# A change to a kernel

A Trainium2 kernel in raw Bass. Each change is traced through the code before it is run; then its result is given, and at the end why.

## The inputs

From the reference program:

~~~python
D_MODEL = 1024
BATCH = 1
SEQ = 256
DEPTH = 1
CHUNK = 64
HEAD_DIM = 64
N_HEADS_A = 8
N_HEADS_B = 8
D_A = N_HEADS_A * HEAD_DIM
D_B = N_HEADS_B * HEAD_DIM
D_MIX = D_A + D_B
N_LEFT_CHUNKS = 8
BAND_CHUNKS = N_LEFT_CHUNKS + 1
REL_CLIP = 128
Q_BLOCK = 128
D_FF = 2816
CONV_WIDTH = 3
LN_EPS = 1e-5
DEEPNORM_ALPHA = (2.0 * DEPTH) ** 0.25
DEEPNORM_BETA = (8.0 * DEPTH) ** -0.25
PROJ_COLS = 3 * D_A + N_HEADS_A + 3 * D_B
SPLITS = (D_A, 2 * D_A, 3 * D_A, 3 * D_A + N_HEADS_A,
          3 * D_A + N_HEADS_A + D_B, 3 * D_A + N_HEADS_A + 2 * D_B)
DEPTH_2 = 2
RET_HEADS = 4
RET_DK = 256
RET_DV = 512
RET_CHUNK = 128
MLA_HEADS = 8
MLA_NOPE = 128
MLA_ROPE = 64
MLA_V = 128
MLA_Q_RANK = 256
MLA_KV_RANK = 256
ATTN_Q_BLOCK = 128
MOBA_HEADS = 16
MOBA_DH = D_MODEL // MOBA_HEADS
MOBA_BLOCK = 256
MOBA_TOPK = 3
MOBA_Q_CHUNK = 32
ROPE_THETA = 10000.0
RMS_EPS = 1e-6
NEG = -1e30
DN_ALPHA = (2.0 * DEPTH_2) ** 0.25
DN_BETA = (8.0 * DEPTH_2) ** -0.25
N_ODD = DEPTH_2 // 2
def setup_inputs(seed=0):
    out = dict(first_inputs(seed))
    for name, value in second_inputs(seed + 1).items():
        if name != "x":
            out[name + "_2"] = value
    return out
def setup_inputs(seed=0):
    import zlib
    import numpy as np
    out = dict(_drawn_inputs(seed))
    spreads = {}
    factors = {'rel_bias': 3.554,
     'conv_b': 6.068,
     'ln2_b': 2.72,
     'q_norm_even_2': 8.0,
     'w_uq_even_2': 2.99,
     'kv_norm_even_2': 8.0}
    for name, (base, spread) in spreads.items():
        noise = np.random.default_rng([zlib.crc32(name.encode()), seed]).standard_normal(out[name].shape)
        drawn = base * np.exp(spread * noise) if base else spread * noise
        out[name] = __import__('jax').numpy.asarray(drawn.astype(out[name].dtype))
    for name, factor in factors.items():
        out[name] = (out[name] * factor).astype(out[name].dtype)
    return out
~~~

## The kernel

This version passes the check below. Parts that the changes do not touch are left out, as marked.

~~~python
from contextlib import ExitStack
import numpy as np
import concourse.bass as bass
from concourse import mybir
ALU = mybir.AluOpType
ACT = mybir.ActivationFunctionType
AX_X = mybir.AxisListType.X
F32 = mybir.dt.float32
F32R = mybir.dt.float32r
I32 = mybir.dt.int32
P = 128
S = 256
NT = S // P
D = 1024
KT = D // P
DFF = 2816
FT = DFF // P
PIECE = 1024
RING = 6
RAW = 5
AHEAD = 4
LATE = 4
TURN_WAIT = 4
NEG = -1e30
LN_EPS = 1e-5
RMS_EPS = 1e-6
ALPHA1 = 2.0 ** 0.25
ALPHA2 = 4.0 ** 0.25
HD = 64
SCALE_64 = HD ** -0.5
SCALE_MLA = 192 ** -0.5
MAGIC = 12582912.0
TWO_PI = 6.283185307179586
PI_HALF = 1.5707963267948966
PI_SAFE = 3.1415925
# ... lines 36 to 38 left out
QA, KA, VA, FA, QB, KB, VB = 0, 512, 1024, 1536, 1544, 2056, 2568
RQ, RK, RV, RG, MQ, MKV, MKR, MG = 0, 1024, 2048, 4096, 6144, 6400, 6656, 6720
def chunks():
    out = []
    def add(name, kind, n_units, src, tiles, who, evac, pick, **kw):
        out.append(dict(name=name, kind=kind, n=n_units, src=src, tiles=tiles, who=who, evac=evac, pick=pick, **kw))
    k8 = list(range(KT))
    def cols(c0, n):
        return list(range(c0, c0 + n))
    def feat(name, c0, s, half):
        add(f"{name}{half}", "F", 2, "X", k8, "act", ("copy_feat", name[0], s, half),
            ("w_in", None, cols(c0 + 256 * half, 256)))
# ... lines 51 to 67 left out
    add("mqkv", "C", 8, "X", k8, "dve", ("rms",),
        ("w_in_even", None, cols(MQ, 256) + cols(MKR, 32) + cols(MKV, 256) + cols(MKR + 32, 32)))
    def mla(half):
        add(f"mg{half}", "A", 4, "X", k8, "dve", ("gate", 0), ("w_in_even", None, cols(MG + 512 * half, 512)),
            after_job=16 + 4 * half)
        heads = range(4 * half, 4 * half + 4)
        add(f"mlaq{half}", "Q1", 2, "S", [20, 21], "dve", ("mla_q", half),
            ("w_uq_even", [0, 1], [c for h in heads for c in cols(192 * h, 128)]
             + [c for h in heads for c in cols(192 * h + 128, 64)]), after_job=16 + 4 * half)
        add(f"mlakv{half}", "Q2", 2, "S", [22, 23], "act", ("mla_kv", half),
            ("w_ukv_even", [0, 1], [c for h in heads for c in cols(256 * h, 128)]
             + [c for h in heads for c in cols(256 * h + 128, 128)]), after_job=16 + 4 * half)
    def ret_qk(pair):
        for name, c0 in (("k", RK), ("q", RQ)):
            add(f"r{name}{pair}", "A", 4, "X", k8, "dve", ("rope", name, 1 - pair, 256),
                ("w_in_even", None, [c0 + 256 * h + c for h in (2 * pair, 2 * pair + 1) for c in even_perm]),
                after_job=24 * pair)
    def ret_vg(r):
        s = 1 - r % 2
        add(f"rv{r}", "A", 4, "X", k8, "act", ("copy_tok", s), ("w_in_even", None, cols(RV + 512 * r, 512)),
            after_ret=max(r - 1, 0), after_job=24 if r == 1 else 0)
        add(f"rg{r}", "A", 4, "X", k8, "dve", ("gate", s), ("w_in_even", None, cols(RG + 512 * r, 512)),
            after_ret=max(r - 1, 0), after_job=24 if r == 1 else 0)
# ... lines 91 to 99 left out
    for half in (0, 1):
        s = 1 - half
        for name, c0 in (("k", 1024), ("q", 0)):
            add(f"m{name}{half}", "A", 4, "X", k8, "dve", ("rope", name, s, 64), ("w_in_odd", None, cols(c0 + 512 * half, 512)),
                after_ret=4, by_token=(name, half) == ("k", 0))
        add(f"mv{half}", "A", 4, "X", k8, "act", ("copy_tok", s), ("w_in_odd", None, cols(2048 + 512 * half, 512)),
# ... lines 106 to 108 left out
    add("out3", "B", 8, "S", k8, "dve", ("norm", 3), ("w_out_odd", k8, None))
    width = dict(F=1, A=2, B=4, C=4, Q1=4, Q2=4)
    at, held, n_act, n_dve, u = 0, [None] * 4, 0, 0, 0
    for c, ch in enumerate(out):
        w = width[ch["kind"]]
        at = (at + w - 1) // w * w % 4
        ch["bank"], ch["before"] = at, {b: held[b] for b in range(at, at + w) if held[b] is not None}
        for b in range(at, at + w):
            held[b] = c
        at = (at + w) % 4
        ch["u0"] = u
        u += ch["n"]
        if ch["who"] == "act":
            n_act += 1
        else:
            n_dve += 1
        ch["count"] = n_act if ch["who"] == "act" else n_dve
    return out
CH = chunks()
BY = {ch["name"]: i for i, ch in enumerate(CH)}
PIECES = [(c, i) for c, ch in enumerate(CH) for i in range(ch["n"])]
NU = len(PIECES)
def piece_size(u):
    c, i = PIECES[u]
    return 576 if CH[c]["kind"] == "C" else 512 if (CH[c]["kind"], i) == ("Q1", 1) else PIECE
JOBS = []
for h in range(8):
    JOBS.append(dict(kind="fox", s=0, h=h, needs=["vA", "f", f"kA{h // 4}", f"qA{h // 4}"]))
for h in range(8):
    JOBS.append(dict(kind="band", s=1, h=h, needs=["vB", f"kB{h // 4}", f"qB{h // 4}"]))
for h in range(8):
    JOBS.append(dict(kind="mla", s=0, h=h % 4, needs=[f"mlaq{h // 4}", f"mlakv{h // 4}", f"mg{h // 4}"]))
for h in range(16):
    JOBS.append(dict(kind="moba", s=1 - h // 8, h=h % 8, needs=[f"m{x}{h // 8}" for x in ("k", "q", "v", "gt")]))
for j, job in enumerate(JOBS):
    job["dv"] = 128 if job["kind"] == "mla" else 64
TJ = []
def new_t(src, dst, split, bank, needs, tiles=1):
    TJ.append(dict(src=src, dst=dst, split=split, bank=bank, needs=needs, tiles=tiles))
    return len(TJ) - 1
def plan():
    order, given, pending, deferred = [], set(), [], []
    state = dict(hi=0, lo=0, wait=0)
    def emit(step, *gives):
        order.append(step)
        given.update(gives)
    def background():
        if pending and pending[0][0] <= given:
            _, steps, gives = pending.pop(0)
            for st in steps:
                emit(st)
            given.update(gives)
    def require(names):
        while not names <= given:
            if deferred and not pending[0][0] <= given:
                flush_turns()
            need, steps, gives = pending.pop(0)
            assert need <= given, (names - given, need - given)
            for st in steps:
                emit(st)
            given.update(gives)
    def split_to(u, parts=("hi", "lo")):
        for part in parts:
            while state[part] < min(u, NU):
                emit((f"split_{part}", state[part]))
                state[part] += 1
    def flush_turns():
        while deferred:
            rope_turns()
    def evacuate(c):
        name, kind = CH[c]["name"], CH[c]["evac"][0]
        if kind in ("rope", "mla_q", "rms"):
            flush_turns()
        emit(("evac", c))
        if kind in ("rope", "mla_q"):
            deferred.append((name, 0))
            state["wait"] = TURN_WAIT
        else:
            given.add(name)
    def run(name, rate, needs=lambda i: set(), early=0, between=(), tail=()):
        c = BY[name]
        ch = CH[c]
# ... lines 191 to 196 left out
        for x, half in enumerate(halves):
            i, part = half[:2]
            u = ch["u0"] + i
            require(needs(i))
            if early and half == (0, 1):
                for st in between:
                    emit(st)
            emit(("mm", ch["u0"] + i) + half[1:])
            if late and i == n - 1 and part == 0:
                emit(("norm_first", ch["evac"][1]))
            if late and half == (n - 1, 1, 0):
                for q in range(2):
                    emit(("norm_rest", ch["evac"][1], 0, q))
                emit(("norm_half", ch["evac"][1]))
            if late and i >= n - late:
                split_to(ch["u0"] + n - late + RING)
            elif i < early:
# ... lines 214 to 219 left out
                split_to(u + AHEAD + 1)
            if deferred:
                state["wait"] -= 1
                if state["wait"] <= 0:
                    rope_turns()
            if x == len(halves) - 1:
                for st in tail:
                    emit(st)
                evacuate(c)
            for _ in range(rate):
                background()
    def rope_turns():
        name, i = deferred.pop()
        kind = CH[BY[name]]["evac"]
        dst = ("attn", kind[1], kind[2]) if kind[0] == "rope" else ("qpe",)
        emit(("turn", new_t(("rot", i), dst + (i,), False, 3, BY[name], 2)))
        if kind[0] == "rope" and i == 0:
            deferred.append((name, 2))
        else:
            given.add(name)
    def attention(jobs):
        n = len(jobs)
        for i in range(n + 3):
            steps, need, gives = [], set(), set()
            if i < n:
                need = set(JOBS[jobs[i]]["needs"])
                steps.append(("scores", jobs[i]))
            if i >= 3:
                j = jobs[i - 3]
                job = JOBS[j]
                per = P // job["dv"]
                if (j + 1) % per == 0:
                    tile = (j % 16 if job["kind"] in ("fox", "band") else j - 16 if job["kind"] == "mla" else j - 24) // per
                    steps.append(("turn", new_t(("y", j), ("S", tile), True, (jobs[0] + i + 1) % 2, j)))
                    gives.add(f"{'L1' if j < 16 else 'L2' if j < 24 else 'L3'}y{tile}")
            if i < n:
                steps.append(("soft", jobs[i]))
            pending.append((need, steps, gives))
            steps = []
            if 1 <= i <= n:
                steps += [("pt", jobs[i - 1])]
            if 2 <= i <= n + 1:
                steps += [("pv", jobs[i - 2])]
            if steps:
                pending.append((set(), steps, set()))
    def retention(r):
        s = set([f"rk{r // 2}", f"rq{r // 2}"])
        pending.append((s, [("ret_s", r)], set()))
        pending.append((s | {f"rv{r}", f"rg{r}"}, [("ret_o", r)], set()))
        pending.extend((set(), [], set()) for _ in range(3))
        for i in (0, 2):
            t = new_t(("ry", r, i), ("S", 8 + 4 * r + i), True, 3 if i == 0 else 0, r, 2)
            pending.append((set(), [("turn", t)], {f"L2y{8 + 4 * r + i}", f"L2y{9 + 4 * r + i}"}))
    def turn_x(base, t):
        return [("turn", new_t(("x", t, q), ("X", t, q), True, 2 * t + q, base)) for q in range(2)]
    def norm_second(l, u):
        split_to(u)
        emit(("norm_rest", l, 1, 0))
        emit(("norm_rest", l, 1, 1))
        return turn_x(l + 1, 1)
    emit(("load", "start"))
    for st in turn_x(0, 0) + turn_x(0, 1):
# ... lines 282 to 293 left out
    emit(("load", "ln", 0))
    run("out1", 1, lambda i: {f"L1y{i}"}, tail=turn_x(1, 0))
    for st in norm_second(0, 0):
        emit(st)
# ... lines 298 to 312 left out
    for i in (0, 2):
        emit(("turn", new_t(("mn", i), ("S", 20 + i), True, 3, 0, 2)))
    for name in ("mlaq0", "mlakv0"):
        run(name, 0)
# ... lines 317 to 339 left out
    run("rv3", 1)
    run("rg3", 1)
    emit(("load", "ln", 2))
    run("out2", 1, lambda i: {f"L2y{i}"}, tail=turn_x(3, 0))
    rest = norm_second(2, CH[BY["mk0"]]["u0"] + 3)
    run("mk0", 0, early=3, between=rest)
    for name in ("mq0", "mv0", "mgt0"):
        run(name, 0)
    attention(range(24, 32))
    for name in ("mk1", "mq1", "mv1", "mgt1"):
        run(name, 1)
    attention(range(32, 40))
    emit(("load", "ln", 3))
    run("out3", 1, lambda i: {f"L3y{i}"})
    for q in range(2):
        emit(("norm_rest", 3, 1, q))
    emit(("store",))
    assert not pending, pending
    return order
ORDER = plan()
assert [s[1] for s in ORDER if s[0] == "evac"] == list(range(len(CH)))
RANK = {n: i for i, n in enumerate(s[1] for s in ORDER if s[0] == "turn")}
SPLITS = [s[1] for s in ORDER if s[0] == "turn" and TJ[s[1]]["split"]]
SPLIT_RANK = {n: i for i, n in enumerate(SPLITS)}
BANKS = dict(scores=lambda n: [n % 2], pt=lambda n: [2], pv=lambda n: [3], turn=lambda n: [TJ[n]["bank"]],
             ret_s=lambda n: [0], ret_o=lambda n: [1, 2])
BANK_BEFORE = {}
_last = {}
for _s in ORDER:
    if _s[0] in BANKS:
        _banks = BANKS[_s[0]](_s[-1])
        BANK_BEFORE[_s] = sorted({_last[b] for b in _banks if b in _last})
        _last.update({b: _s for b in _banks})
FILLED = {}
_seen = {}
for _s in ORDER:
    if _s[0] == "turn":
        d = TJ[_s[1]]["dst"]
        if d[0] == "S":
            for _i in range(TJ[_s[1]]["tiles"]):
                _seen[("S", d[1] + _i)] = _s[1]
        elif d[0] == "X":
            _seen[d] = _s[1]
        else:
            _seen[d[:3] if d[0] == "attn" else d[:1]] = _s[1]
    elif _s[0] in ("mm", "scores", "ret_s"):
        FILLED[_s] = dict(_seen)
Y_TURN = {TJ[n]["src"][1]: n for n in RANK if TJ[n]["src"][0] == "y"}
_tiles = sorted(Y_TURN)
Y_SLOT = {j: i % 2 for i, j in enumerate(_tiles)}
Y_BEFORE = {}
for _i, _j in enumerate(_tiles):
    for _k in range(_j - P // JOBS[_j]["dv"] + 1, _j + 1):
        Y_SLOT[_k] = _i % 2
        if _i >= 2:
            Y_BEFORE[_k] = Y_TURN[_tiles[_i - 2]]
ROT_READ, _r = {}, None
for _s in ORDER:
    if _s[0] == "turn" and TJ[_s[1]]["src"][0] in ("rot", "mn", "kpe"):
        _r = _s[1]
    elif _s[0] == "evac":
        ROT_READ[_s[1]] = _r
RET_TURN = {r: max((n for n in RANK if TJ[n]["src"][:2] == ("ry", r)), key=RANK.get) for r in range(4)}
CONST = {}
_at = 0
for _name, _n in (("ident", P), ("causal", 3 * P), ("band", P), ("cumA", 4), ("cumB", 4),
                  ("inv64", 32), ("inv256", 128)):
    CONST[_name] = (_at, _at + _n)
    _at += _n
NCONST = _at
def constants():
    c = np.zeros((P, NCONST), np.float32)
    def put(name, a):
        c[:, CONST[name][0]:CONST[name][1]] = a
# ... lines 414 to 426 left out
def decay_table():
    g = 1.0 - 2.0 ** (-5.0 - np.arange(4, dtype=np.float64))
    d = np.arange(S)[None, :] - np.arange(P)[:, None]
    t = np.where(d[None] >= 0, g[:, None, None] ** np.maximum(d, 0)[None], 0.0) / 16.0
    return np.ascontiguousarray(t.transpose(1, 0, 2)).astype(np.float32)
def build(nc, t):
    with ExitStack() as ctx:
        def sb(name, shape, dt=F32):
            return ctx.enter_context(nc.sbuf_tensor(name, shape, dt))
        def sem(name):
            return ctx.enter_context(nc.semaphore(name))
# ... lines 438 to 448 left out
        qT = [sb(f"qT{s}", [P, 4, S]) for s in (0, 1)]
        kT = [sb(f"kT{s}", [P, 4, S]) for s in (0, 1)]
        vv = [sb(f"v{s}", [P, NT, 512]) for s in (0, 1)]
        gate = sb("gate", [P, 2, NT, 512])
        qpeT = sb("qpeT", [P, 2, S])
        kpeT = sb("kpeT", [P, 1, S])
# ... lines 455 to 464 left out
        cumA = rot[:, 0, :].rearrange("p (g s) -> p g s", g=2)
        cumB = rot[:, 1, :].rearrange("p (g s) -> p g s", g=2)
        acc = ctx.enter_context(nc.psum_tensor("acc", [P, 4, 512], F32))
        job = ctx.enter_context(nc.psum_tensor("job", [P, 4, 512], F32))
        fox = rtmp[:, :, :].rearrange("p t (a s) -> p (t a) s", a=2)
# ... lines 470 to 492 left out
        def const(name):
            a, b = CONST[name]
            return cst[:, a:b]
# ... lines 496 to 499 left out
        t_ready, t_hi, t_lo = sem("t_ready"), sem("t_hi"), sem("t_lo")
        sc_ready, max_done, exp_done = sem("sc_ready"), sem("max_done"), sem("exp_done")
# ... lines 502 to 524 left out
        ROT = [c for c, ch in enumerate(CH) if ch["evac"][0] in ("rope", "rms", "mla_q")]
        ROPES = [c for c in ROT if CH[c]["evac"][0] != "rms"]
        GATE = [c for c, ch in enumerate(CH) if ch["evac"][0] == "gate"]
        POW = []
        for s_ in ORDER:
            if s_[0] == "norm_first":
                POW.append(("norm", s_[1], 0))
            elif s_[0] == "evac" and CH[s_[1]]["evac"][0] == "norm":
                POW.append(("norm", CH[s_[1]]["evac"][1], 1))
            elif s_[0] == "evac" and CH[s_[1]]["evac"][0] == "rms":
                POW.append(("rms",))
            elif s_[0] == "ret_o":
                POW.append(("ret", s_[1]))
        def chunk_waits(eng, c, banks):
            waits = {}
            for b in banks:
                if b not in CH[c]["before"]:
                    continue
                old = CH[CH[c]["before"][b]]
                kind = old["evac"][0]
                if b < 2 and kind == "norm":
                    waits[pow_in] = POW.index(("norm", old["evac"][1], 0)) + 1
                elif b < 2 and kind == "mla_q":
                    waits[qn_copied] = 1 + old["evac"][1]
                elif b < 2 and kind == "mla_kv":
                    waits[kn_copied] = 1 + old["evac"][1]
                elif b < 2 and kind == "rms":
                    waits[raw_copied] = 1
                else:
                    who = evac_act if old["who"] == "act" else evac_dve
                    waits[who] = max(waits.get(who, 0), old["count"])
            for who, n in waits.items():
                eng.wait_ge(who, n)
        def wait_chunk_evac(eng, name):
            ch = CH[BY[name]]
            eng.wait_ge(evac_act if ch["who"] == "act" else evac_dve, ch["count"])
        def after_waits(eng, ch):
            if ch.get("after_job"):
                eng.wait_ge(y_done, ch["after_job"])
            if ch.get("after_ret"):
                eng.wait_ge(ry_done, ch["after_ret"])
        def place(n):
            return job[:, TJ[n]["bank"], :]
        def bank_free(eng, step):
            for before in BANK_BEFORE[step]:
                kind, n = before[0], before[-1]
                if kind == "scores":
                    eng.wait_ge(max_done, n + 1)
                elif kind == "pt":
                    eng.wait_ge(pt_copied, n + 1)
                elif kind == "pv":
                    eng.wait_ge(y_done, n + 1)
                elif kind == "ret_s":
                    eng.wait_ge(rp_done, n + 1)
                elif kind == "ret_o":
                    eng.wait_ge(ry_done, n + 1)
                elif TJ[n]["split"]:
                    eng.wait_ge(t_lo, SPLIT_RANK[n] + 1)
                else:
                    eng.wait_ge(t_hi, RANK[n] + 1)
        @block.sync
        def _(sp):
            def load_piece(u):
                n = piece_size(u)
                if u >= RAW:
                    sp.wait_ge(lo_done, u - RAW + 1)
                sp.dma_start(raw[:, u % RAW, 0:n], t["w"][u, :, 0:n]).then_inc(landed[u % RAW], 16)
            for step in ORDER:
                if step == ("load", "start"):
                    sp.dma_start(ident, t["const"][:, 0:P]).then_inc(ident_in, 16)
                    for i in range(2 * NT):
                        tt, q = divmod(i, 2)
# ... lines 597 to 616 left out
            sp.wait_ge(stored, 16 * 2 * NT)
        @block.tensor
        def _(pe):
            def three(out, a_hi, a_lo, b_hi, b_lo, start, stop):
                nc.tensor.matmul(out, a_hi, b_hi, start=start, stop=False)
                nc.tensor.matmul(out, a_hi, b_lo, start=False, stop=False)
                return nc.tensor.matmul(out, a_lo, b_hi, start=False, stop=stop)
            def wait_operand(step, ch, keys):
                seen = FILLED[step]
                if ch["name"] == "down":
                    pe.wait_ge(h_lo, max(k[1] for k in keys) + 1)
                else:
                    pe.wait_ge(t_lo, max(SPLIT_RANK[seen[k]] for k in keys) + 1)
            def mm(step):
                u, part, whole = step[1], step[2], len(step) == 3
# ... lines 632 to 635 left out
                kind, b0, tiles = ch["kind"], ch["bank"], ch["tiles"]
                if kind in ("Q1", "Q2"):
                    if part == 0:
                        chunk_waits(pe, c, (2 * i, 2 * i + 1))
                elif i == 0 and kind in ("B", "C"):
                    chunk_waits(pe, c, (2 * part, 2 * part + 1))
                elif i == 0 and ch.get("by_token"):
                    chunk_waits(pe, c, (b0 + part,))
                elif i == 0 and part == 0:
                    chunk_waits(pe, c, range(b0, b0 + (2 if kind == "A" else 1)))
                if part == 0:
                    pe.wait_ge(lo_done, u + 1)
                last = None
                if kind == "F":
                    wait_operand(step, ch, [("X", tt, part) for tt in range(NT)])
                    for k in range(4 * part, 4 * part + 4):
                        w = slice(k * P, (k + 1) * P)
                        last = three(acc[:, b0, i * S:(i + 1) * S], wh[:, w], wl[:, w], hi[:, k, :], lo[:, k, :],
                                     k == 0, k == KT - 1)
                elif ch.get("by_token"):
                    tt = part
                    wait_operand(step, ch, [("X", tt, 2 * i // 4)])
                    for e in range(2):
                        x = 2 * i + e
                        w = slice(e * 512, (e + 1) * 512)
                        last = three(acc[:, b0 + tt, :], hi[:, x, tt * P:(tt + 1) * P], lo[:, x, tt * P:(tt + 1) * P],
                                     wh[:, w], wl[:, w], x == 0, x == len(tiles) - 1)
                elif kind == "A":
                    x = 2 * i + part
                    k = tiles[x]
                    wait_operand(step, ch, [("X", tt, k // 4) for tt in range(NT)])
                    w = slice(part * 512, (part + 1) * 512)
                    for tt in range(NT):
                        last = three(acc[:, b0 + tt, :], hi[:, k, tt * P:(tt + 1) * P], lo[:, k, tt * P:(tt + 1) * P],
                                     wh[:, w], wl[:, w], x == 0, x == len(tiles) - 1)
                elif kind in ("B", "C"):
                    k, tt = tiles[i], part
                    wait_operand(step, ch, [("X", tt, k // 4)] if ch["src"] == "X" else [("S", k)])
                    n = 512 if kind == "B" else 288
                    for nn in range(2) if whole else [step[3]]:
                        w = slice(nn * n, (nn + 1) * n)
                        last = three(acc[:, b0 + tt * 2 + nn, 0:n], hi[:, k, tt * P:(tt + 1) * P],
                                     lo[:, k, tt * P:(tt + 1) * P], wh[:, w], wl[:, w], i == 0, i == len(tiles) - 1)
                    if kind == "B" and part == 0 and i == ch["n"] - 1:
                        last.then_inc(first_done, 1)
                    if not whole and step[3] == 0 and i == ch["n"] - 1:
                        last.then_inc(half_done, 1)
                elif i == 0:
                    wait_operand(step, ch, [("S", k) for k in tiles])
                    for f in (2 * part, 2 * part + 1):
                        for x, k in enumerate(tiles):
                            w = slice(x * 512 + f * P, x * 512 + f * P + P)
                            last = three(acc[:, b0 + f // 2, (f % 2) * S:(f % 2 + 1) * S], wh[:, w], wl[:, w],
                                         hi[:, k, :], lo[:, k, :], x == 0, x == 1)
                else:
                    n = 256 if kind == "Q1" else 512
                    for x, k in enumerate(tiles):
                        w = slice(x * n, x * n + n)
                        last = three(acc[:, b0 + 2 + part, 0:n], hi[:, k, part * P:(part + 1) * P],
                                     lo[:, k, part * P:(part + 1) * P], wh[:, w], wl[:, w], x == 0, x == 1)
                if part == 1 and (whole or step[3] == 1):
                    last.then_inc(w_used, 1)
            def scores(step):
                j = step[1]
                jb = JOBS[j]
                s, h = jb["s"], jb["h"]
                for name in jb["needs"]:
                    if CH[BY[name]]["evac"][0] not in ("gate", "rope", "forget"):
                        wait_chunk_evac(pe, name)
                bank_free(pe, step)
                out = job[:, j % 2, :]
                blocks = [(out[:, 0:P], 0, P), (out[:, P:3 * P], 1, S)]
                seen = FILLED[step]
                if jb["kind"] in ("mla", "moba"):
                    keys = [("qpe",), ("kpe",)] if jb["kind"] == "mla" else [("attn", "q", s), ("attn", "k", s)]
                    pe.wait_ge(t_hi, max(RANK[seen[k]] for k in keys) + 1)
                for dst, tt, nk in blocks:
                    q = slice(tt * P, (tt + 1) * P)
                    if jb["kind"] == "mla":
                        lo_p = 64 * (h % 2)
                        nc.tensor.matmul(dst, qT[s][:, h, q], kT[s][:, h, 0:nk], start=True, stop=False)
                        last = nc.tensor.matmul(dst, qpeT[lo_p:lo_p + 64, h // 2, q], kpeT[lo_p:lo_p + 64, 0, 0:nk],
                                                start=False, stop=True)
                    else:
                        lo_p = 64 * (h % 2)
                        fox = jb["kind"] == "fox"
                        last = nc.tensor.matmul(dst, qT[s][lo_p:lo_p + 64, h // 2, q], kT[s][lo_p:lo_p + 64, h // 2, 0:nk],
                                                start=True, stop=not fox)
                        if fox:
                            wait_chunk_evac(pe, "f")
                            r = 32 * (h % 4)
                            last = nc.tensor.matmul(dst, cumA[r:r + 4, h // 4, q], cumB[r:r + 4, h // 4, 0:nk],
                                                    start=False, stop=True)
                last.then_inc(sc_ready, 1)
            def pt(step):
                j = step[1]
                pe.wait_ge(exp_done, j + 1)
                bank_free(pe, step)
                for b in range(3):
                    last = nc.tensor.transpose(job[:, 2, b * P:(b + 1) * P], pr[:, j % 2, b * P:(b + 1) * P], ident)
                last.then_inc(pt_ready, 1)
            def pv(step):
                j = step[1]
                jb = JOBS[j]
                s, h, dv = jb["s"], jb["h"], jb["dv"]
                pe.wait_ge(pt_copied, j + 1)
                bank_free(pe, step)
                b = ptb[:, j % 2, :]
                v = slice(h * dv, (h + 1) * dv)
                nc.tensor.matmul(job[:, 3, 0:dv], b[:, 0:P], vv[s][:, 0, v], start=True, stop=True)
                nc.tensor.matmul(job[:, 3, P:P + dv], b[:, P:2 * P], vv[s][:, 0, v], start=True, stop=False)
                nc.tensor.matmul(job[:, 3, P:P + dv], b[:, 2 * P:3 * P], vv[s][:, 1, v], start=False, stop=True)\
                    .then_inc(o_ready, 1)
            def turn(step):
                n = step[1]
                tj = TJ[n]
                kind = tj["src"][0]
                bank_free(pe, step)
                out = place(n)
                if kind == "x":
                    _, tt, q = tj["src"]
                    if tj["needs"] == 0:
                        pe.wait_ge(x_in[2 * tt + q], 16)
                        pe.wait_ge(ident_in, 16)
                    else:
                        pe.wait_ge(x_ready, 2 * NT * (tj["needs"] - 1) + 2 * tt + q + 1)
                    for i in range(4):
                        k = 4 * q + i
                        last = nc.tensor.transpose(out[:, i * P:(i + 1) * P], res[:, tt, k * P:(k + 1) * P], ident)
                else:
                    for tt in range(NT):
                        if kind == "rot":
                            pe.wait_ge(rot_ready, NT * ROT.index(tj["needs"]) + tt + 1)
                            src = rot[:, tt, tj["src"][1] * P:]
                        elif kind == "kpe":
                            pe.wait_ge(rot_ready, NT * ROT.index(BY["mqkv"]) + tt + 1)
                            src = ryb[:, tt, 0:P]
                        elif kind == "mn":
                            pe.wait_ge(mn_ready, tt + 1)
                            src = rot[:, tt, tj["src"][1] * P:]
                        elif kind == "y":
                            pe.wait_ge(y_done, tj["src"][1] + 1)
                            src = yb[:, Y_SLOT[tj["src"][1]], tt, :]
                        else:
                            pe.wait_ge(ry_done, tj["src"][1] + 1)
                            src = ryb[:, tt, tj["src"][2] * P:]
                        for i in range(tj["tiles"]):
# ... lines 783 to 785 left out
            def ret_s(step):
                r = step[1]
                s = 1 - r // 2
                seen = FILLED[step]
                pe.wait_ge(t_hi, max(RANK[seen[("attn", "q", s)]], RANK[seen[("attn", "k", s)]]) + 1)
                bank_free(pe, step)
                b = 2 * (r % 2)
# ... lines 793 to 798 left out
            def ret_o(step):
                r = step[1]
                s = 1 - r % 2
                wait_chunk_evac(pe, f"rv{r}")
                pe.wait_ge(rp_done, r + 1)
                bank_free(pe, step)
                b = ptb[:, r % 2, :]
                nc.tensor.matmul(job[:, 1, :], b[:, 0:P], vv[s][:, 0, :], start=True, stop=True)
                nc.tensor.matmul(job[:, 2, :], b[:, P:2 * P], vv[s][:, 0, :], start=True, stop=False)
                nc.tensor.matmul(job[:, 2, :], b[:, 2 * P:3 * P], vv[s][:, 1, :], start=False, stop=True)\
                    .then_inc(ro_ready, 1)
            for step in ORDER:
# ... lines 811 to 822 left out
                elif step[0] == "ret_o":
                    ret_o(step)
        def wait_acc(eng, c):
            eng.wait_ge(w_used, CH[c]["u0"] + CH[c]["n"])
        def t_dest(n):
            tj = TJ[n]
# ... lines 829 to 844 left out
        def _(act):
            def split(u):
                n = piece_size(u)
                act.wait_ge(landed[u % RAW], 16 * (u // RAW + 1))
                if u >= RING:
                    act.wait_ge(w_used, u - RING + 1)
                nc.scalar.activation(w_hi[:, u % RING, 0:n], raw[:, u % RAW, 0:n], ACT.Copy).then_inc(hi_done, 1)
            def turn(n):
                hi, _, src = t_dest(n)
                act.wait_ge(t_ready, RANK[n] + 1)
                nc.scalar.activation(hi, src, ACT.Copy).then_inc(t_hi, 1)
            def evac(c):
                ch = CH[c]
# ... lines 858 to 896 left out
                elif kind == "forget":
                    act.wait_ge(z_ready, 1)
                    for i, (a, f, kw) in enumerate(((0, ACT.Abs, {}), (1, ACT.Exp, dict(scale=-1.0)),
                                                    (1, ACT.Ln, dict(bias=1.0)))):
                        nc.scalar.activation(fox[:, 1, :], fox[:, a, :], f, **kw).then_inc(ln_ready, 1)
                        act.wait_ge(ln_ready, i + 1)
                elif kind == "conv":
# ... lines 904 to 913 left out
            def soft(j):
                act.wait_ge(max_done, j + 1)
                if j >= 3:
                    act.wait_ge(y_done, j - 2)
                b = j % 2
                nc.scalar.activation(pr[:, b, 0:P], pr[:, b, 0:P], ACT.Exp, bias=neg_max[:, b, 0:1],
                                     accum_out=rsum[:, j % 3, 0:1])
                nc.scalar.activation(pr[:, b, P:3 * P], pr[:, b, P:3 * P], ACT.Exp, bias=neg_max[:, b, 1:2],
                                     accum_out=rsum[:, j % 3, 1:2]).then_inc(exp_done, 1)
            def pt(j):
                act.wait_ge(pt_ready, j + 1)
                if j >= 2:
                    act.wait_ge(o_ready, j - 1)
                if j in (24, 25):
                    act.wait_ge(ro_ready, 4)
                nc.scalar.activation(ptb[:, j % 2, :], job[:, 2, 0:3 * P], ACT.Copy).then_inc(pt_copied, 1)
            def gelu(j):
                act.wait_ge(evac_dve, CH[BY[f"up{j}"]]["count"])
                nc.scalar.activation(gel[j % 2], conv[j % 2][:, 1, :], ACT.Gelu_apprx_tanh).then_inc(gelu_done, 1)
            def h_split(j):
                act.wait_ge(h_done, j + 1)
                nc.scalar.activation(S_hi[:, j, :], hh[j % 2], ACT.Copy).then_inc(h_hi, 1)
# ... lines 936 to 957 left out
        def _(dve):
            chained = [0]
            def link(ins):
                chained[0] += 1
                ins.then_inc(dve_chain, 1)
                dve.wait_ge(dve_chain, chained[0])
            def split(u):
                n = piece_size(u)
                dve.wait_ge(hi_done, u + 1)
                if u >= RING:
                    dve.wait_ge(w_used, u - RING + 1)
                nc.vector.tensor_tensor(w_lo[:, u % RING, 0:n], raw[:, u % RAW, 0:n],
                                        w_hi[:, u % RING, 0:n].bitcast(F32), ALU.subtract).then_inc(lo_done, 1)
            def turn(n):
                if TJ[n]["split"]:
                    hi, lo, src = t_dest(n)
                    dve.wait_ge(t_hi, RANK[n] + 1)
                    nc.vector.tensor_tensor(lo, src, hi.bitcast(F32), ALU.subtract).then_inc(t_lo, 1)
            def rope(c):
                ch = CH[c]
# ... lines 978 to 1004 left out
            def evac(c):
# ... lines 1006 to 1039 left out
                elif kind == "forget":
                    dve.wait_ge(bf_in, 16)
                    nc.vector.tensor_scalar(fox[:, 0, :], acc[:, b0, 0:S], bforget, None, ALU.add).then_inc(z_ready, 1)
                    dve.wait_ge(z_ready, 1)
                    dve.wait_ge(ln_ready, 3)
# ... lines 1045 to 1065 left out
            def soft(j):
                jb = JOBS[j]
                b = j % 2
                dve.wait_ge(sc_ready, j + 1)
                if j >= 2:
                    dve.wait_ge(pt_ready, j - 1)
# ... lines 1072 to 1086 left out
                nc.vector.tensor_reduce(neg_max[:, b, 1:2], pr[:, b, P:3 * P], AX_X, ALU.max, negate=True)\
                    .then_inc(max_done, 1)
            def pv(j):
                jb = JOBS[j]
                b, dv, h = j % 3, jb["dv"], jb["h"]
# ... lines 1092 to 1104 left out
                if gated:
                    wait_chunk_evac(dve, [n for n in jb["needs"] if n.startswith("mg")][0])
                for tt in range(NT):
                    o = yb[:, slot, tt, (j % per) * dv:(j % per + 1) * dv]
# ... lines 1109 to 1115 left out
            def h_split(j):
                dve.wait_ge(h_hi, j + 1)
                nc.vector.tensor_tensor(S_lo[:, j, :], hh[j % 2], S_hi[:, j, :].bitcast(F32), ALU.subtract).then_inc(h_lo, 1)
# ... lines 1119 to 1134 left out
            def norm_sum(c, tt, q):
                ch = CH[c]
                last = nc.vector.scalar_tensor_tensor(
                    res[:, tt, q * 512:(q + 1) * 512], res[:, tt, q * 512:(q + 1) * 512],
                    ALPHA1 if ch["evac"][1] < 2 else ALPHA2, acc[:, ch["bank"] + 2 * tt + q, :], ALU.mult, ALU.add)
                if (tt, q) == (1, 1):
                    last.then_inc(evac_dve, 1)
                    dve.wait_ge(evac_dve, ch["count"])
                else:
                    link(last)
                return nc.vector.bn_stats(stats[:, tt, q, :], res[:, tt, q * 512:(q + 1) * 512])
            def norm_variance(tt):
                link(nc.vector.bn_aggr(mv[:, tt, :], stats[:, tt, :, :]))
                nc.vector.tensor_scalar(rstd_in[:, tt:tt + 1], mv[:, tt, 1:2], LN_EPS, None, ALU.add).then_inc(pow_in, 1)
            def norm_first(c):
                dve.wait_ge(first_done, CH[c]["evac"][1] + 1)
                norm_sum(c, 0, 0)
                link(norm_sum(c, 0, 1))
                norm_variance(0)
            def norm_half(c):
                dve.wait_ge(half_done, CH[c]["evac"][1] + 1)
                link(norm_sum(c, 1, 0))
            def norm_last(c):
                link(norm_sum(c, 1, 1))
                norm_variance(1)
            def norm_rest(l, tt, q):
                v = slice(q * 512, (q + 1) * 512)
                dve.wait_ge(ln_g_in, 16 * (l + 1))
                link(nc.vector.scalar_tensor_tensor(res[:, tt, v], res[:, tt, v], mv[:, tt, 0:1], gb[:, 1, v],
                                                    ALU.subtract, ALU.mult))
                dve.wait_ge(ln_b_in, 16 * (l + 1))
                dve.wait_ge(pow_done, POW.index(("norm", l, tt)) + 1)
                nc.vector.scalar_tensor_tensor(res[:, tt, v], res[:, tt, v], rstd[:, tt:tt + 1], gb[:, 0, v],
                                               ALU.mult, ALU.add).then_inc(x_ready, 1)
            def ret_s(r):
                dve.wait_ge(rs_ready, r + 1)
                dve.wait_ge(o_ready, 24)
                if r >= 2:
                    dve.wait_ge(ro_ready, r - 1)
                if r == 0:
                    dve.wait_ge(even_in, 16)
                nc.vector.tensor_tensor(ptb[:, r % 2, 0:S], job[:, 0, 0:S], decay[:, r, :], ALU.mult)
                nc.vector.tensor_tensor(ptb[:, r % 2, S:S + P], job[:, 0, S:S + P], decay[:, r, 0:P], ALU.mult)\
                    .then_inc(rp_done, 1)
# ... lines 1179 to 1222 left out
        def _(pool):
            nc.gpsimd.memset(half_neg, -0.5).then_inc(pool_chain, 1)
            nc.gpsimd.memset(fox[:, 3, :], 1.0).then_inc(half_ready, 1)
            pool.wait_ge(pool_chain, 1)
            def power(key, a, b):
                i = POW.index(key)
                pool.wait_ge(pow_in, i + 1)
                nc.gpsimd.tensor_tensor(rstd[:, a:b], rstd_in[:, a:b], half_neg[:, 0:b - a], ALU.pow).then_inc(pow_done, 1)
# ... lines 1231 to 1252 left out
            for step in ORDER:
# ... lines 1254 to 1264 left out
                elif step[0] == "ret_o":
                    power(("ret", step[1]), 0, 2)
                elif step[0] == "gelu":
                    j = step[1]
                    pool.wait_ge(gelu_done, j + 1)
                    if j >= 2:
                        pool.wait_ge(h_lo, j - 1)
                    nc.gpsimd.tensor_tensor(hh[j % 2], conv[j % 2][:, 0, :], gel[j % 2], ALU.mult).then_inc(h_done, 1)
                elif step[0] == "load" and step[1] == "ln":
                    l = step[2]
                    pool.wait_ge(*((max_done, 16), (x_ready, 2 * NT), (ry_done, 3), (y_done, 32))[l])
                    pool.dma_start(gb[:, 1, :], t["ln_gain"][l].partition_broadcast(P)).then_inc(ln_g_in, 16)
                    pool.wait_ge(*((max_done, 16), (x_ready, 2 * NT), (ry_done, 4), (y_done, 40))[l])
                    pool.dma_start(gb[:, 0, :], t["ln_bias"][l].partition_broadcast(P)).then_inc(ln_b_in, 16)
                elif step == ("load", "even"):
                    pool.wait_ge(y_done, 16)
                    pool.dma_start(rgain, t["rms_gain"].partition_broadcast(P)).then_inc(rg_in, 16)
def lay_out(inputs):
    a = {k: np.asarray(v) for k, v in inputs.items()}
    w = np.zeros((NU, P, PIECE), np.float32)
    forget = np.zeros((D, P), np.float32)
    b_forget = np.zeros((P, 1), np.float32)
    for h in range(8):
        for r in (0, 1):
            at = 32 * (h % 4) + 2 * (h // 4) + r
            forget[:, at] = a["w_in"][0][:, FA + h]
            b_forget[at, 0] = a["b_forget"][0][h]
    for u, (c, i) in enumerate(PIECES):
        ch = CH[c]
        name, rows, cols = ch["pick"]
        key = name if name in ("w_in", "w_out", "w_up", "w_down") else name + "_2"
        m = forget if ch["name"] == "f" else a[key][0]
        m = m if cols is None else m[:, cols]
        m = m.reshape(m.shape[0] // P, P, -1)
        if rows is not None:
            m = m[rows]
        kind = ch["kind"]
        if kind == "F":
            block = m[:, :, i * P:(i + 1) * P]
        elif kind == "A":
            block = m[2 * i:2 * i + 2]
        elif kind in ("B", "C"):
            block = m[i:i + 1]
        else:
            block = m[:, :, 0:512] if i == 0 else m[:, :, 512:]
        block = block.transpose(1, 0, 2).reshape(P, -1)
        assert block.shape[1] == piece_size(u)
        w[u, :, 0:block.shape[1]] = block
    at = np.minimum(P + np.arange(P)[:, None] - np.arange(S)[None, :], 128) + 128
    cw = np.concatenate([a["conv_w"][0], a["conv_b"]], 0)
    return {
        "w": w,
        "const": constants(),
        "decay": decay_table(),
        "x": a["x"],
        "b_forget": b_forget,
        "bias": a["rel_bias"][0][:, at].transpose(1, 0, 2),
        "conv": cw.reshape(4, 2, FT, P).transpose(3, 0, 1, 2),
        "positions_2": a["positions_2"].reshape(NT, P).T,
# ... lines 1324 to 1327 left out
def kernel(**inputs):
    import concourse.bacc as _bacc
    from concourse.bass_utils import run_bass_kernel_spmd as _run
    nc = _bacc.Bacc("TRN2", target_bir_lowering=False, num_devices=1)
    arrays, t = {}, {}
    for name, a in lay_out(inputs).items():
        a = np.ascontiguousarray(a)
        arrays[f"in_{name}"] = a
        t[name] = nc.dram_tensor(f"in_{name}", a.shape, mybir.dt.from_np(a.dtype), kind="ExternalInput").ap()
    t["out"] = nc.dram_tensor("out_0", (1, S, D), F32, kind="ExternalOutput").ap()
    build(nc, t)
    r = _run(nc, [arrays], core_ids=[0])
    return r.results[0]["out_0"]
~~~

## The check

Each version is built for the chip and then run in the instruction-level simulator with its race detector on. The run must end, and the outputs must be finite and agree with the reference within bounds. A version can fail by a data race, a semaphore race, a deadlock, NaN or inf, wrong values, a read of memory that it has not written, or a refusal by the build. The simulator fills memory that was never written with NaN and refuses most reads of bytes that still belong to an earlier tile.

## Change 1, to the kernel above

~~~diff
--- before.py
+++ after.py
@@ -142,6 +142,8 @@
     JOBS.append(dict(kind="moba", s=1 - h // 8, h=h % 8, needs=[f"m{x}{h // 8}" for x in ("k", "q", "v", "gt")]))
 for j, job in enumerate(JOBS):
     job["dv"] = 128 if job["kind"] == "mla" else 64
+def cum_row(h):
+    return 64 * (h % 2) + 32 * (h // 2 % 2)
 TJ = []
 def new_t(src, dst, split, bank, needs, tiles=1):
     TJ.append(dict(src=src, dst=dst, split=split, bank=bank, needs=needs, tiles=tiles))
@@ -241,8 +243,8 @@
         n = len(jobs)
         for i in range(n + 3):
             steps, need, gives = [], set(), set()
-            if i < n:
-                need = set(JOBS[jobs[i]]["needs"])
+            if i < n and i % 2 == 0:
+                need = set(JOBS[jobs[i]]["needs"] + JOBS[jobs[i + 1]]["needs"])
                 steps.append(("scores", jobs[i]))
             if i >= 3:
                 j = jobs[i - 3]
@@ -250,7 +252,7 @@
                 per = P // job["dv"]
                 if (j + 1) % per == 0:
                     tile = (j % 16 if job["kind"] in ("fox", "band") else j - 16 if job["kind"] == "mla" else j - 24) // per
-                    steps.append(("turn", new_t(("y", j), ("S", tile), True, (jobs[0] + i + 1) % 2, j)))
+                    steps.append(("turn", new_t(("y", j), ("S", tile), True, 3, j)))
                     gives.add(f"{'L1' if j < 16 else 'L2' if j < 24 else 'L3'}y{tile}")
             if i < n:
                 steps.append(("soft", jobs[i]))
@@ -361,7 +363,7 @@
 RANK = {n: i for i, n in enumerate(s[1] for s in ORDER if s[0] == "turn")}
 SPLITS = [s[1] for s in ORDER if s[0] == "turn" and TJ[s[1]]["split"]]
 SPLIT_RANK = {n: i for i, n in enumerate(SPLITS)}
-BANKS = dict(scores=lambda n: [n % 2], pt=lambda n: [2], pv=lambda n: [3], turn=lambda n: [TJ[n]["bank"]],
+BANKS = dict(scores=lambda n: [0, 1], pt=lambda n: [2], pv=lambda n: [3], turn=lambda n: [TJ[n]["bank"]],
              ret_s=lambda n: [0], ret_o=lambda n: [1, 2])
 BANK_BEFORE = {}
 _last = {}
@@ -569,7 +571,7 @@
             for before in BANK_BEFORE[step]:
                 kind, n = before[0], before[-1]
                 if kind == "scores":
-                    eng.wait_ge(max_done, n + 1)
+                    eng.wait_ge(max_done, n + 2)
                 elif kind == "pt":
                     eng.wait_ge(pt_copied, n + 1)
                 elif kind == "pv":
@@ -697,36 +699,40 @@
                     last.then_inc(w_used, 1)
             def scores(step):
                 j = step[1]
-                jb = JOBS[j]
-                s, h = jb["s"], jb["h"]
-                for name in jb["needs"]:
+                pair = (j, j + 1)
+                s, kind = JOBS[j]["s"], JOBS[j]["kind"]
+                for name in JOBS[j]["needs"] + JOBS[j + 1]["needs"]:
                     if CH[BY[name]]["evac"][0] not in ("gate", "rope", "forget"):
                         wait_chunk_evac(pe, name)
+                if kind == "fox":
+                    wait_chunk_evac(pe, "f")
                 bank_free(pe, step)
-                out = job[:, j % 2, :]
-                blocks = [(out[:, 0:P], 0, P), (out[:, P:3 * P], 1, S)]
                 seen = FILLED[step]
-                if jb["kind"] in ("mla", "moba"):
-                    keys = [("qpe",), ("kpe",)] if jb["kind"] == "mla" else [("attn", "q", s), ("attn", "k", s)]
+                if kind in ("mla", "moba"):
+                    keys = [("qpe",), ("kpe",)] if kind == "mla" else [("attn", "q", s), ("attn", "k", s)]
                     pe.wait_ge(t_hi, max(RANK[seen[k]] for k in keys) + 1)
-                for dst, tt, nk in blocks:
+                for tt, c0, nk in ((0, 0, P), (1, P, S)):
                     q = slice(tt * P, (tt + 1) * P)
-                    if jb["kind"] == "mla":
-                        lo_p = 64 * (h % 2)
-                        nc.tensor.matmul(dst, qT[s][:, h, q], kT[s][:, h, 0:nk], start=True, stop=False)
-                        last = nc.tensor.matmul(dst, qpeT[lo_p:lo_p + 64, h // 2, q], kpeT[lo_p:lo_p + 64, 0, 0:nk],
-                                                start=False, stop=True)
-                    else:
-                        lo_p = 64 * (h % 2)
-                        fox = jb["kind"] == "fox"
-                        last = nc.tensor.matmul(dst, qT[s][lo_p:lo_p + 64, h // 2, q], kT[s][lo_p:lo_p + 64, h // 2, 0:nk],
-                                                start=True, stop=not fox)
-                        if fox:
-                            wait_chunk_evac(pe, "f")
-                            r = 32 * (h % 4)
-                            last = nc.tensor.matmul(dst, cumA[r:r + 4, h // 4, q], cumB[r:r + 4, h // 4, 0:nk],
-                                                    start=False, stop=True)
-                last.then_inc(sc_ready, 1)
+                    last = {}
+                    for i in pair:
+                        h, dst = JOBS[i]["h"], job[:, i % 2, c0:c0 + nk]
+                        rows = slice(64 * (h % 2), 64 * (h % 2) + 64)
+                        if kind == "mla":
+                            nc.tensor.matmul(dst, qT[s][:, h, q], kT[s][:, h, 0:nk], start=True, stop=False)
+                        else:
+                            last[i] = nc.tensor.matmul(dst, qT[s][rows, h // 2, q], kT[s][rows, h // 2, 0:nk],
+                                                       start=True, stop=kind != "fox")
+                    for i in pair:
+                        h, dst = JOBS[i]["h"], job[:, i % 2, c0:c0 + nk]
+                        rows = slice(64 * (h % 2), 64 * (h % 2) + 64)
+                        if kind == "mla":
+                            last[i] = nc.tensor.matmul(dst, qpeT[rows, h // 2, q], kpeT[rows, 0, 0:nk], start=False, stop=True)
+                        elif kind == "fox":
+                            r = slice(cum_row(h), cum_row(h) + 4)
+                            last[i] = nc.tensor.matmul(dst, cumA[r, h // 4, q], cumB[r, h // 4, 0:nk], start=False, stop=True)
+                    if tt == 1:
+                        for i in pair:
+                            last[i].then_inc(sc_ready, 1)
             def pt(step):
                 j = step[1]
                 pe.wait_ge(exp_done, j + 1)
@@ -1286,7 +1292,7 @@
     b_forget = np.zeros((P, 1), np.float32)
     for h in range(8):
         for r in (0, 1):
-            at = 32 * (h % 4) + 2 * (h // 4) + r
+            at = cum_row(h) + 2 * (h // 4) + r
             forget[:, at] = a["w_in"][0][:, FA + h]
             b_forget[at, 0] = a["b_forget"][0][h]
     for u, (c, i) in enumerate(PIECES):
~~~

### Trace

1. The hunks, in the diff's order.
- `cum_row(h)` is added: a row base 64*(h%2) + 32*(h//2%2).
- `attention`: `("scores", j)` is emitted only for even i, with both jobs' needs.
- The y turn moves from bank `(jobs[0]+i+1)%2` to bank 3 of `job`.
- `BANKS["scores"]` becomes `[0, 1]`.
- `bank_free`: a preceding scores step is waited as `max_done >= n + 2`.
- `scores` computes two heads, interleaved, into banks 0 and 1, with two increments of `sc_ready`.
- `lay_out`: forget columns and `b_forget` rows use `cum_row(h) + 2*(h//4) + r`.

2. Row mapping. For h = 0..7, `cum_row` gives 0, 64, 32, 96, 0, 64, 32, 96. The old base gave 0, 32, 64, 96 twice. The offset 2*(h//4)+r is unchanged, so heads 0 and 4 use rows 0..1 and 2..3 of one strip, and all 16 rows stay distinct. The reader takes `cumA[r, h//4, q]` with `slice(cum_row(h), cum_row(h)+4)`, which matches the writer in `lay_out`. Could the `cumA`/`cumB` constants or the forget evac tie a head to a strip? Those lines are left out. In the old layout each of the four strips served one head of each group with the same arithmetic and the same 2*(h//4)+r offset, so a strip permutation needs no other change on the printed lines. Bases 0, 32, 64, 96 are legal row tile positions under the TensorE page of the Trainium skill.

3. Parity. Fox has h=j, band h=j-8, mla h=(j-16)%4, moba h=(j-24)%8. All give h%2 == j%2, and `job[:, i % 2]`, where i is the job number, agrees with the bank that `soft(j)` reads. Printed ranges 24..32 and 32..40 have even starts and lengths, so `jobs[i + 1]` exists. The earlier `attention` calls are left out.

4. Accumulation inside a pair, fox, j=0. For tt=0: QK head 0, columns 0:128 of bank 0, start; QK head 1, bank 1, start; cum head 0, bank 0, stop; cum head 1, bank 1, stop. Then tt=1 uses columns 128:384, start again. Does the second start destroy the first group's bits while it is open? A start clears the bits of its own bank only, and at tt=1 both tt=0 groups are complete. Completed data is not cleared. Mla follows the same pattern with a full 128-row first matmul. Band and moba have single-matmul groups.

5. Row tiles into one bank. The Trainium skill's PSUM page warns of writes from different row tiles into one bank at once. Fox head 2: QK on rows 0..63 and cum on rows 32..35, both bank 0; the rows overlap. Head 3: QK 64..127 and cum 96..99, bank 1. The neighbour with disjoint rows is always the other head, in the other bank: cum head 0 next to QK head 1, then cum head 1 next to the tt=1 QK of head 0. Band and moba neighbours alternate banks as well. Closed: rows that can overlap in time never share a bank here.

6. `sc_ready`. `last` is rebuilt for each tt; at tt=1 it holds a matmul for both j and j+1, in the first loop for band/moba and in the second for mla/fox. Increments follow on `last[j]` then `last[j+1]`, values j+1 and j+2. `soft(j)` waits j+1. When `last[j]` ends, every matmul into bank 0 of the pair is earlier in PE order, and matmuls complete in program order. DVE may then read bank 0 while PE writes bank 1, a different bank. Last pair 38, 39: values 39 and 40. Totals are unchanged.

7. Could `max_done >= n + 2` wait for something later? Scores(2) waits max_done 2, from soft(1). Order: item 0 = scores 0, soft 0; item 1 = soft 1, then pt 0; item 2 = scores 2. Soft(1) needs sc_ready 2 only. Middle: scores(28) waits 28 from soft(27), which needs pt_ready 26 from pt(25), emitted in the second part of item 26's job. That precedes scores(28). Last: scores(38) waits 38 from soft(37), emitted earlier.

8. Another claimant of bank 0 or 1 between scores(j) and soft(j+1) would wait for j+2 and perhaps block PE before pt(j-1). The printed claimants are `turn_x`, ret turns, `ret_s` and `ret_o`. Rope and mn turns use bank 3. `turn_x(1, 0)` follows the requirement of every L1 tile, so scores(14) and soft(15) are past, and it waits max_done 16. Retention sits behind the mla jobs in the FIFO `pending`, since its DVE step already waits `o_ready, 24`; after scores(22) it waits max_done 24. `turn_x(3, 0)` follows all L2 tiles, and jobs 24.. are appended later. No printed case falls inside a pair.

9. First scores: banks 0 and 1 were last held by the start turns, two `("turn", n)` tuples. `sorted` handles them, and both get a `t_lo` wait. Mixed kinds later sort by string first, so no comparison fails.

10. Bank 3 for y turns. Per job in mla, item i: turn y(i-3), then soft(i), then pt(i-1), pv(i-2). Does the turn overwrite o before DVE reads it? Bank 3's last user is pv(i-3) or a rope turn. A pv is waited as y_done i-2, already the turn's own wait; a rope turn as `t_hi`. Then pv(i-2) waits `t_lo` at SPLIT_RANK+1. The ACT turn needs t_ready, the DVE turn needs t_hi, and both stand before soft(i) in ORDER, so no cycle arises. In 64-wide jobs the turn comes every second job with the same neighbours. `place(n)` takes the bank from TJ; the source in `t_dest` is left out.

11. Operands for the early head. The needs of both jobs are required and waited. Pairs (2,3) and (4,5) do not cross `h//4`; mla and moba pairs stay in one half. Rope inputs come through `FILLED[step]` and t_hi, and rope names enter `given` only after their second turn. The `f` wait moves ahead of both heads, and `f` is in the fox needs. Reads of qT/kT occur earlier than before, so the `y_done` guards on overwrites still cover them.

12. Removed waits: scores no longer waits t_lo of a y turn, but that bank is no longer shared with it. S tiles keep `wait_operand`; yb slots keep `Y_BEFORE`, with turn order unchanged.

13. Weighing: no fault emerges. The riskiest new access is the y turn into bank 3 between two pv steps, closed by `eng.wait_ge(y_done, n + 1)` before it and `eng.wait_ge(t_lo, SPLIT_RANK[n] + 1)` after. Second is the pair's overwrite of both banks, closed by `max_done, n + 2`. The residue is the unseen constants and dispatch loops. The forecast is a pass.

Verdict before the run: it passes the check (chance of passing: 88 in 100).

### Result

The version passed the check. It also gave the right result on a Trainium2 chip.

## Why change 1 passed

A near version failed with a data race:

~~~text
PsumBankConflict: PSUM bank conflict (core 0): Activation READ(job) and the earlier PE WRITE(job) both use PSUM bank 7, partitions 0-31, and nothing orders them: the earlier instruction is PE instruction #338 and engine Activation is only synchronized with PE instructions through #321.
Prior Instruction I-970 :  PE Matmult out=[dt.float32@job_set+1664:[[2048, 128], [1, 64]]] in=[dt.float32@v0_set+128:[[1024, 128], [1, 64]], dt.float32@ptb_set+128:[[768, 128], [1, 128]]] start_tensor_calc=True stop_tensor_calc=False tile_size=(128, 128) tile_position=(0, 0) 
[cut]
~~~

From that version to this one:

~~~diff
--- before.py
+++ after.py
@@ -364,9 +364,5 @@
 SPLITS = [s[1] for s in ORDER if s[0] == "turn" and TJ[s[1]]["split"]]
 SPLIT_RANK = {n: i for i, n in enumerate(SPLITS)}
-def turn_banks(n):
-    if TJ[n]["src"][0] == "y":
-        return [4]
-    return [3, 4] if TJ[n]["bank"] == 3 else [TJ[n]["bank"]]
-BANKS = dict(scores=lambda n: [0, 1], pt=lambda n: [2], pv=lambda n: [3], turn=turn_banks,
+BANKS = dict(scores=lambda n: [0, 1], pt=lambda n: [2], pv=lambda n: [3], turn=lambda n: [TJ[n]["bank"]],
              ret_s=lambda n: [0], ret_o=lambda n: [1, 2])
 BANK_BEFORE = {}
@@ -571,5 +567,5 @@
                 eng.wait_ge(ry_done, ch["after_ret"])
         def place(n):
-            return job[:, 3, S:] if TJ[n]["src"][0] == "y" else job[:, TJ[n]["bank"], :]
+            return job[:, TJ[n]["bank"], :]
         def bank_free(eng, step):
             for before in BANK_BEFORE[step]:
~~~

The y turn moved into bank 3 of `job`, the bank `pv` writes, is where this could most easily have broken. `BANKS` now names that bank for both: `pv=lambda n: [3]` and `turn=lambda n: [TJ[n]["bank"]]`. Before the transposes, `bank_free` waits `y_done` for the previous pv. Before the next pv it waits `eng.wait_ge(t_lo, SPLIT_RANK[n] + 1)`. DVE raises `t_lo` only after `t_hi`, so both readers have finished.

The near version placed y turns at `job[:, 3, S:]`, still bank 3 of `job`, but booked them as `[4]`. A pv then found no y turn in `BANK_BEFORE`. The message's write is `job_set+1664` = 3*512+128, the second pv matmul. `v0_set+128` with width 64 means head 2, and `ptb_set+128` means slot 0. Jobs 2 and 34 both fit; job 2 is likely. The Activation instruction is cut; it is likely the hi copy of the preceding y turn, which for job 2 is y 1, issued just before pv(2).

Disjoint columns do not help. The Trainium skill's PSUM page says engines must be kept apart by bank and quadrant, and the message applies the same rule.

The trace in hindsight. The forecast was right. Step 10 decided it: for mla item i, bank 3 goes pv(i-3), turn y(i-3), pv(i-2), with `y_done` at i-2 before the turn and `t_lo` after it. The near version's run confirms that this was the real risk.



Several steps lean on unseen lines. Step 7's "needs sc_ready 2 only" has part of `soft` left out. Step 8 infers the place of retention from a DVE wait. Step 2 takes the forget evac and constants on trust, and step 10 does so for `t_dest`. The pass settles these for the simulator, and the correct chip result supports them there.

To carry over. When PSUM outputs are moved to another bank or to spare columns of one, check that the bookkeeping behind the waits names the physical bank. Disjoint columns do not separate a TensorE write from a ScalarE read in the same bank and quadrant.
